# A change to a kernel

A Trainium2 kernel in raw Bass for eight cores. Each change is traced through the code before it is run; then its result is given, and at the end why.

## The inputs

From the reference program:

~~~python
D_MODEL = 1024
BATCH = 4
SEQ = 4096
DEPTH = 1
CHUNK = 64
LEFT_CHUNKS = 8
BAND = (LEFT_CHUNKS + 1) * CHUNK
D_MIX = D_MODEL
D_ATTN = D_MIX // 2
HEAD_DIM = 64
N_HEADS = D_ATTN // HEAD_DIM
D_CONV = D_MIX - D_ATTN
CONV_GROUPS = 8
CONV_WIDTH = 31
MAX_REL = 128
D_FF = 2816
D_IN = 3 * D_ATTN + 2 * D_CONV
EPS = 1e-6
NEG_INF = -1e30
kernel_name = "hymba_conformer_chunk_attn_conv_block"
def setup_inputs(seed: int = 0) -> dict:
    key = jax.random.key(seed)
    ks = jax.random.split(key, 20)
    L = DEPTH
    f32 = jnp.float32
    def normal(k, shape, scale):
        return jax.random.normal(k, shape, f32) * scale
    def gain(k, shape):
        return 1.0 + 0.02 * jax.random.normal(k, shape, f32)
    return {
        "x": jax.random.normal(ks[0], (BATCH, SEQ, D_MODEL), f32),
        "ffn1_norm": gain(ks[1], (L, D_MODEL)),
        "ffn1_gate": normal(ks[2], (L, D_MODEL, D_FF), D_MODEL ** -0.5),
        "ffn1_up": normal(ks[3], (L, D_MODEL, D_FF), D_MODEL ** -0.5),
        "ffn1_down": normal(ks[4], (L, D_FF, D_MODEL), D_FF ** -0.5),
        "mix_norm": gain(ks[5], (L, D_MODEL)),
        "w_in": normal(ks[6], (L, D_MODEL, D_IN), D_MODEL ** -0.5),
        "rel_bias": normal(ks[7], (L, 2 * MAX_REL + 1, N_HEADS), 0.1),
        "dw_kernel": normal(ks[8], (L, CONV_WIDTH, D_CONV), CONV_WIDTH ** -0.5),
        "dw_bias": normal(ks[9], (L, D_CONV), 0.02),
        "conv_ln_g": gain(ks[10], (L, D_CONV)),
        "conv_ln_b": normal(ks[11], (L, D_CONV), 0.02),
        "w_out": normal(ks[12], (L, D_MIX, D_MODEL), D_MIX ** -0.5),
        "ffn2_norm": gain(ks[13], (L, D_MODEL)),
        "ffn2_gate": normal(ks[14], (L, D_MODEL, D_FF), D_MODEL ** -0.5),
        "ffn2_up": normal(ks[15], (L, D_MODEL, D_FF), D_MODEL ** -0.5),
        "ffn2_down": normal(ks[16], (L, D_FF, D_MODEL), D_FF ** -0.5),
        "final_norm": gain(ks[17], (D_MODEL,)),
    }
~~~

## The kernel

This version passes the check below. Parts that the changes do not touch are left out, as marked.

~~~python
import numpy as np
from collections import namedtuple
from contextlib import ExitStack
import concourse.bass as bass
import concourse.mybir as mybir
from concourse.bass_utils import run_bass_kernel_spmd
F32 = mybir.dt.float32
BF16 = mybir.dt.bfloat16
AF = mybir.ActivationFunctionType
ALU = mybir.AluOpType
D = 1024
DFF = 2816
EPS = 1e-6
HALF = [(0, 12), (12, 10)]
CS_GAIN = 0
CS_DWB = 32
CS_LNG = 64
CS_LNB = 96
CS_RB = 128
CS_N = 136
CC_U = 5
CC_S = 0
CC_I = 80 * CC_U
CC_O = CC_I + 128
CC_N = CC_O + 128
C2_N = 80 * (16 - CC_U)
FB = [[[(1, 2, 0), (1, 2, 0)], [(3, 4), (3, 4)]], [[(0, 1, 2), (1, 2)], [(3, 4), (3, 4)]]]
COLS = [[(384, 512), (0, 512), (0, 512), (0, 512), (0, 512)], [(0, 512), (0, 512), (0, 512), (0, 512), (0, 384)]]
OWN = [(1, 2), (3, 4)]
XS = [0, 1, 2, 0, 1]
HS = [0, 1, 2, 0, 2]
KS = [0, 1, 2, 0, 1]
CSTEPS = [(144, 128), (128, 112)]
CFRONT = [(16, 0), (0, 0)]
HIST = 4
TABLES = 4
RAW = [(1, 2), (0, 1, 2)]
CONVS = [[3,3],[2,3]]
AFFINE = [[(3,),(3,)],[(3,),(3,)]]
ENDS = [((0, 256), (256, 512)), ((0, 256), (256, 384))]
STEPS = [
    ([(-1, 0, 512, 0)], (0, 128, 256), (448,)),
    ([(0, 0, 512, 0)], (0, 256, 128), ()),
    ([(-4, 0, 128, 0), (-2, 0, 384, 128)], None, (64, 448)),
    ([(-3, 0, 256, 0), (2, 256, 512, 256)], (256, 512, 128), (192,)),
    ([(3, 384, 512, 0), (1, 128, 512, 128)], (0, 384, 0), ()),
]
STEPS_FRONT = [
    ([(-1, 0, 512, 0)], (0, 128, 256), (448,)),
    ([(0, 0, 512, 0)], (0, 256, 128), ()),
    ([(1, 128, 512, 128)], (128, 384, 128), ()),
    ([(2, 256, 512, 256)], (256, 512, 128), ()),
    ([(3, 384, 512, 0)], (0, 128, 128), ()),
]
STEPS_SHORT = [
    ([(-1, 0, 384, 0)], (0, 128, 256), ()),
    ([(0, 0, 384, 0)], (0, 256, 128), ()),
    ([(-4, 0, 128, 0), (-2, 0, 384, 128)], None, (64, 448)),
    ([(-3, 0, 256, 0), (2, 256, 384, 256)], (256, 384, 128), (192,)),
    ([(1, 128, 384, 128)], (128, 384, 128), ()),
]
def steps_of(part, b):
    if part == 0 and b == 1:
        return STEPS_FRONT
    if part == 1 and b == 4:
        return STEPS_SHORT
    return STEPS
def step_columns(pieces):
    return min(c for _, _, _, c in pieces), max(c + q1 - q0 for _, q0, q1, c in pieces)
def width(part, b):
    return COLS[part][b][1] - COLS[part][b][0]
def blk(b):
    return (b - 1) % 2
ADDED = {(0, 0, 3): 7, (0, 0, 4): 4, (0, 2, 2): 4, (0, 2, 4): 4, (0, 1, 1): 6, (0, 1, 3): 6, (0, 3, 1): 6, (0, 3, 3): 6,
         (1, 0, 2): 4, (1, 0, 3): 7, (1, 0, 4): 4, (1, 2, 2): 4, (1, 2, 4): 4, (1, 1, 1): 6, (1, 1, 3): 6, (1, 3, 1): 6,
         (1, 3, 3): 6}
LAG = 2
EARLY = [[4,4],[4,6]]
AHEAD = [[7, 7], [4, 4]]
SHARE = [[[3, 2, 2, 2], [3, 2, 2, 2]], [[3, 3, 3, 3], [2, 2, 1, 1]]]
SPOTS = [4, 4, 1, 3, 0, 2]
def attention_plan(front, bs, ahead, fill):
    out = []
    steps = [(0, 0, 0)] * front + [(b, j, s) for b in bs for j in range(4) for s in range(5)]
    last = [s == (4 if b > 0 else 0) for b, j, s in steps]
    nq = 0
    def scores(upto):
        nonlocal nq
        while nq < min(upto, len(steps)):
            out.append(("qk",) + steps[nq])
            nq += 1
    scores(2)
    out += ahead
    late = None
    for e in range(len(steps) + LAG + 5):
        k = e - LAG
        if e < len(steps):
            out.append(("ex",) + steps[e])
            out.append(("em",) + steps[e])
        if late is not None and e == late[2] + 2:
            out.append(("nl",) + late[:2])
        if late is not None and e == late[2] + 3:
            out += [("nx",) + late[:2], ("at",) + late[:2]]
            late = None
        if 0 <= k < len(steps) and last[k]:
            out.append(("pv",) + steps[k])
            late = steps[k][:2] + (e,)
            out.append(("oc",) + late[:2])
            scores(e + 3)
            out += fill[k]
        elif 0 <= k < len(steps):
            scores(e + 3)
            out.append(("pv",) + steps[k])
            out += fill[k]
        else:
            scores(e + 3)
    return out
def added(part, w, b):
    return ADDED.get((part, w, b), 0)
def make_plan(part):
    P = []
    fa, fb, fc = FB[part][0][0]
    def gu(f, b, pc, f2):
        if part == 0 and b == 0 and f2 == 1:
            return
        P.append(("gu", f, b, pc, f2))
        taken(f, b, pc, f2)
    def taken(f, b, pc, f2):
        if f == 0 and b in RAW[part]:
            P.extend([("gx", f, b, pc, f2), ("gs", f, b, pc, f2), ("gy", f, b, pc, f2), ("gm", f, b, pc, f2)])
        else:
            P.extend([("gs", f, b, pc, f2), ("gm", f, b, pc, f2)])
    def sq(w, b, *kcs):
        for k in kcs:
            P.append(("sq", w, b, k))
            if 0 < k < added(part, w, b):
                P.append(("sa", w, b, k))
    def st(w, b, *kcs):
        P.extend(("st", w, b, k) for k in kcs if k >= added(part, w, b) - 1)
    def rs(w, b):
        P.append(("rs", w, b))
    def ap(w, b, *kcs):
        P.extend(("ap", w, b, k) for k in kcs)
    def ffn(sb, f):
        bs = FB[part][sb][f]
        if sb == 0 and f == 0:
# ... lines 147 to 195 left out
            for pc in range(3 if part == 1 else 0):
                for f2 in range(2):
                    gu(0, fc, pc, f2)
            first = 3
        elif f == 0:
            u = 0
# ... lines 202 to 220 left out
            for pc in range(3):
                for f2 in range(2):
# ... lines 223 to 225 left out
                    u += 1
            first = 3
        else:
            nb = bs[1]
# ... lines 230 to 239 left out
            gu(1, bs[0], 1, 1)
            front = len(bs) == 3
            for pc in range(2):
                for f2 in range(2):
                    if front and pc == 0:
                        sq(2, 0, *range(4 * f2, 4 * f2 + 4))
                    gu(1, nb, pc, f2)
                    if front and pc == 0:
                        st(2, 0, *range(4 * f2, 4 * f2 + 4))
                    if front and pc == 0 and f2 == 1:
                        rs(2, 0)
                    if front and pc == 1 and f2 == 0:
                        ap(2, 0, *range(8))
            for pc in range(2 if front else 0):
                for f2 in range(2):
                    gu(1, 0, pc, f2)
            first = 2
        for hf, (f0, nf) in enumerate(HALF):
            for pc in range(f0 // 2, (f0 + nf) // 2):
                if pc < first:
                    continue
                for b in bs:
# ... lines 262 to 269 left out
            else:
                last_down(sb, f, [(b,) for b in bs] if len(bs) == 2 else [(1,), (2,), (0,)] if part == 1 else [(1, 0), (2,)])
    def dn(f, b, hf, dg, dm2):
        if part == 0 and b == 0 and dm2 == 0:
            return
        P.append(("dn", f, b, hf, dg, dm2))
        P.append(("rr", f, b, hf, dg, dm2))
# ... lines 277 to 295 left out
    def last_down(sb, f, groups):
# ... lines 297 to 302 left out
        for gi, group in enumerate(groups):
# ... lines 304 to 308 left out
            for i in range(6):
# ... lines 310 to 316 left out
                if i == 0:
                    for a in done:
                        st(nw, a, 6, 7)
                        rs(nw, a)
                behind = len(done) == 2 or (done == (1,) and nw == 3)
                if not behind or i > 0:
                    for b in group:
# ... lines 324 to 326 left out
                if 1 <= i <= 4:
                    n = len(aps) // 4
                    for a, k in aps[n * i - n:n * i]:
                        ap(nw, a, k)
# ... lines 331 to 337 left out
        def stats(n):
            nonlocal k
            for t, i in norm[k:k + n]:
                P.append(("th", t, i))
                if (t, i) == (0, 7):
                    P.append(("rt", 0))
            k += n
# ... lines 345 to 374 left out
    def uc(b, c):
        P.extend([("uc", b, c), ("us", b, c), ("um", b, c)])
    def mix(sb):
        b0, b1 = OWN[sb]
        late = 0 if sb == 0 and part == 1 else b1
        sq(1, late, 6, 7)
        P.append(("uc", b0, 0))
        st(1, late, 6, 7)
        rs(1, late)
        ap(1, late, 0, 1, 2)
        P.extend([("uv", b0, 0), ("us", b0, 0), ("um", b0, 0)])
        ap(1, late, 3, 4, 5)
        uc(b0, 1)
        ap(1, late, 6, 7)
        if sb == 1:
            P.append(("hc",))
        if sb == 1 or part == 0:
            uc(b0, 2)
        tb = [("tb", sb, n) for n in range(TABLES)]
        if sb == 0 and part == 0:
# ... lines 395 to 400 left out
            uc(0, 2)
            P.append(tb[1])
            uc(b0, 3)
            uc(b1, 3)
            P.append(tb[2])
        elif sb == 0:
            uc(b1, 0)
            uc(b1, 1)
            uc(0, 0)
            P.append(("mv", sb, 0))
            uc(b0, 2)
            P.append(tb[0])
            uc(b1, 2)
            uc(0, 2)
            P.append(tb[1])
            uc(b0, 3)
            uc(b1, 3)
            P.append(tb[2])
        else:
            uc(b1, 0)
            uc(b1, 1)
            P.append(("mv", sb, 0))
            P.append(tb[0])
            uc(b1, 2)
            P.append(tb[1])
            uc(b0, 3)
            P.append(tb[2])
            uc(b1, 3)
        P.append(("mv", sb, 1))
        P.extend(tb[3:])
        if sb == 0:
            P.append(("hs",))
        front = 1 if part == 0 and sb == 0 else 0
        later = [(b1, which, j) for which in (1, 0) for j in range(4)]
        later += [(b1, 2, j) for j in range(width(part, b1) // 128)]
        early = later[:EARLY[part][sb]]
        later = later[len(early):]
        keys = [(b0, 1, j) for j in range(4)] + early[:4]
        rest = [(b0, 0, j) for j in range(4)] + [(b0, 2, j) for j in range(4)] + early[4:]
        if front:
            pj = [(0, 1, j) for j in range(4)] + keys
            pj += [x for j in range(4) for x in (rest[j], (0, 0, j))] + [(0, 2, 3)] + rest[4:]
        elif sb == 0:
            pj = [(0, 1, j) for j in range(4)] + keys + rest[:4] + [(0, 2, j) for j in range(4)] + rest[4:]
        else:
            pj = keys + rest
        n = 0
        ln = 0
        done = 0
        for k, g in enumerate(pj):
            P.extend([("pj",) + g + (4 + k % 4, 0), ("pj",) + g + (4 + k % 4, 1)])
            small = front and g[0] == 0
            P.append(("pe",) + g + (1 if n < 16 or small or k >= len(pj) - 3 else (k + 1) % 2,))
            if n == 16 and not small:
                if ln == 0:
                    P.extend([("cx", sb, 14), ("cx", sb, 15), ("lm", sb), ("lr", sb)])
                    norm = norm_pieces(sb)
                    groups = sum(not (front and x[0] == 0) for x in pj[k + 1:])
                else:
                    upto = min(len(norm), -(-len(norm) * ln // groups))
                    P.extend(x for piece in norm[done:upto] for x in piece)
                    done = max(done, upto)
                ln += 1
            for _ in range(0 if k < (3 if front else 1) else 1 if small else CONVS[part][sb]):
                if n < 16:
                    conv(sb, n)
                    n += 1
        P.extend(x for piece in norm[done:] for x in piece)
        P.append(("co", sb))
        fill = [[] for _ in range(42)]
        ahead = []
        places = [-1] * AHEAD[part][sb]
        for pair, n in enumerate(SHARE[part][sb]):
            places += sorted(front + 5 * pair + SPOTS[i] for i in range(n))
        for k, g in enumerate(later):
            for piece in range(2):
                e = places[2 * k + piece]
                at = ahead if e < 0 else fill[e]
                at.append(("pj",) + g + (6 + k % 2, piece))
            at.append(("pe",) + g + (1,))
        for d in range(8):
            fill[front + 22 + 2 * d].append(("wo", b0, d, (4, 5, 6, 7), 6 + d % 2))
            fill[front + 23 + 2 * d] += [("wo", b0, d, (0, 1, 2, 3), 6 + d % 2), ("wr", b0, d, 6 + d % 2)]
        fill[front + 39] += [("sq", 2, b0, k) for k in range(4)]
        P.extend(attention_plan(front, (b0, b1), ahead, fill))
        for d in range(3):
            P.append(("wo", b1, d, (4, 5, 6, 7, 0, 1, 2), d))
            if d == 1:
                st(2, b0, 0, 1, 2, 3)
                sq(2, b0, 4, 5, 6, 7)
        for d in range(3):
            P.extend([("wo", b1, d, (3,), d), ("wr", b1, d, d)])
        st(2, b0, 4, 5, 6, 7)
        rs(2, b0)
        k = 0
        for d in range(3, 8):
            P.append(("wo", b1, d, (4, 5, 6, 7, 0, 1, 2, 3), d % 4))
            n = (1, 2, 1, 2, 1)[d - 3]
            ap(2, b0, *range(k, k + n))
            k += n
            P.append(("wr", b1, d, d % 4))
            if front:
                for d2 in ((0,), (1, 2), (3,), (4, 5), (6, 7))[d - 3]:
                    P.extend([("wo", 0, d2, (4, 5, 6, 7, 0, 1, 2, 3), 4 + d2 % 2), ("wr", 0, d2, 4 + d2 % 2)])
        ap(2, b0, 7)
    def norm_pieces(sb):
        out = []
        for i in range(4):
            out += [[("ls", sb, i)], [("lx", sb, i)]]
            if i > 0:
                out[-2].append(("lc", sb, i - 1))
            if i in AFFINE[part][sb]:
                out.append([("lg", sb, i)])
            elif CFRONT[part][sb]:
                out[-1].append(("lg", sb, i))
        return out + [[("lc", sb, 3)]]
    def conv(sb, n):
        P.extend([("cv", sb, n), ("ce", sb, n), ("cb", sb, n)])
        if n + TABLES < 16:
            P.append(("tb", sb, n + TABLES))
        P.append(("cd", sb, n))
        if n >= 2:
            P.append(("cx", sb, n - 2))
# ... lines 524 to 543 left out
PLANS = [make_plan(part) for part in range(2)]
def sb_of(b):
    return 0 if b < 3 else 1
Programs = namedtuple("Programs", "pe act dve pool sp")
def build_nc():
    nc = bass.Bass("TRN2", target_bir_lowering=False)
    def din(name, shape):
        return nc.dram_tensor(name, list(shape), F32, kind="ExternalInput").ap()
# ... lines 552 to 561 left out
    gmv_d = [[nc.dram_tensor("gmv%d%d" % (sb, i), [128 * 2368], BF16).ap() for i in range(2)] for sb in range(2)]
    cmv_d = [nc.dram_tensor("cmv%d" % sb, [128, 8, 512], BF16).ap() for sb in range(2)]
    cmvM_d = nc.dram_tensor("cmvM", [128, 8, 64], BF16).ap()
    xm_d = nc.dram_tensor("xm", [128, 8, 128], F32).ap()
    part_d = nc.dram_tensor("part", [1, 1], mybir.dt.int32, kind="ExternalInput").ap()
    yout_d = nc.dram_tensor("yout", [5, 128, 4096], F32, kind="ExternalOutput").ap()
    with ExitStack() as es:
        def sb_t(name, shape, dt):
            return es.enter_context(nc.sbuf_tensor(name, list(shape), dt))
        def sem(name):
            return es.enter_context(nc.semaphore(name))
# ... lines 573 to 576 left out
        V = sb_t("V", [128, 3, 4, 4, 192], BF16)
# ... lines 578 to 581 left out
        E = sb_t("E", [128, 8, 384], BF16)
# ... lines 583 to 590 left out
        sp2 = [es.enter_context(nc.psum_tensor("psS%d" % i, [128, 2, 512], F32)) for i in range(2)]
        pso = [es.enter_context(nc.psum_tensor("psO%d" % i, [128, 512], F32)) for i in range(4)]
        ps = [sp2[0][:, 0, :], sp2[0][:, 1, :], sp2[1][:, 0, :], sp2[1][:, 1, :]] + [t[:, :] for t in pso]
        def carve(off, nbytes, dt):
            a = scr[:, off // 4:(off + nbytes) // 4]
            return a if dt is F32 else a.bitcast(dt)
        AT = carve(0, 36864, BF16).rearrange("p (b f t) -> p b f t", b=3, f=12)
# ... lines 598 to 606 left out
        PN = 6
# ... lines 608 to 660 left out
        a_pj = sem("a_pj")
# ... lines 662 to 695 left out
        def program(part):
            PLAN = PLANS[part]
            N = {}
            count = {}
            for it in PLAN:
# ... lines 701 to 707 left out
                key = it
                if kind == "pj":
                    if it[5] == 1:
                        N[it[:4]] = count.get("pj", 0)
                        count["pj"] = count.get("pj", 0) + 1
                    continue
                if kind in ("pe", "wr"):
# ... lines 715 to 724 left out
            SQUARES = [it for it in PLAN if it[0] in ("sq", "sh")]
            def norm_n(w, b):
                return N["rs", w, b]
            def rstd_of(i):
                return sums[:, 0, :] if i == 2 else rstd[:, i % 2, :]
            UNIT = {N[it]: it for it in PLAN if it[0] in ("gu", "uc")}
            def gate_bank_free(h, u):
                if u >= 2 and ("gx",) + UNIT[u - 2][1:] in N:
                    h.wait_ge(v_gx, N[("gx",) + UNIT[u - 2][1:]] + 1)
                elif u >= 2:
                    h.wait_ge(v_pr, u - 1)
            def up_bank_free(h, u):
                if u >= 2 and ("gy",) + UNIT[u - 2][1:] in N:
                    h.wait_ge(v_gy, N[("gy",) + UNIT[u - 2][1:]] + 1)
                elif u >= 2:
                    h.wait_ge(v_pr, u - 1)
            def gate_of(u):
                return second[:, u - 2, :] if u in (2, 3) else tmp[:, u % 2, :]
            def up_done(u):
                return 2 * u + 2 if u > 1 else u + 3
            def gate_done(u):
                return 2 * u + 1 if u > 1 else u + 1
            first_of = FB[part][0][0][0]
            front_of = FB[part][0][0][1]
            def wd(b):
                return width(part, b)
            def by_chunk(flat, n):
                return flat[:, 0:32 * n].rearrange("p (h c t) -> p h c t", h=8, c=4)
            def by_half(flat, n):
                return flat[:, 0:32 * n].rearrange("p (i h c t) -> p i h c t", i=2, h=8, c=2)
# ... lines 755 to 759 left out
            def unit_sums(sb, n0, n1):
                n = 2 * csteps[sb]
                if n0 < cunits[sb]:
                    flat = acc[sb][:, n0 * n:n1 * n]
                else:
                    flat = accM[:, (n0 - cunits[sb]) * n:(n1 - cunits[sb]) * n]
                return flat.rearrange("p (r t) -> p r t", t=csteps[sb])
            def sums_of(sb, i):
                n0, n1, k = 4 * i, 4 * i + 4, cunits[sb]
                return [unit_sums(sb, a, b) for a, b in ((n0, min(n1, k)), (max(n0, k), n1)) if a < b]
            def kept(sb, n):
                m = 4 * csteps[sb]
                i = n % ckept[sb]
                return cbl[:, i * m:(i + 1) * m].rearrange("p (i r t) -> p i r t", i=2, r=2)
            def hidden(f, b, kc):
                if part == 0 and b == 0 and f == 1:
                    return hM[:, kc // 2, kc % 2, :]
                return hb[:, HS[b], kc, COLS[part][b][0]:COLS[part][b][1]]
            def resid(f, b, kc):
                if part == 0 and b == 0 and f == 1:
                    return xM[:, kc, :]
                return xres[:, XS[b], kc, COLS[part][b][0]:COLS[part][b][1]]
            def tiles(b):
                return range(COLS[part][b][0] // 128, COLS[part][b][1] // 128)
            def squares_free(h, q):
                key = SQUARES[q]
                if key[0] == "sq" and key[3] < added(part, key[1], key[2]) - 1:
                    h.wait_ge(v_sa, N["sa", key[1], key[2], max(key[3], 1)] + 1)
                else:
                    h.wait_ge(st_mm, N[("st" if key[0] == "sq" else "th",) + key[1:]] + 1)
            def end_chunk(i):
                return (i + 2) % 8
            for i in range(6):
                N["dn", 1, 4, 1, 1 + i // 2, i % 2] = N["dh", i, 1]
            def query(b, j):
                return qM[:, j, :] if b == 0 else qT[:, blk(b), j, 0:wd(b)]
            def evac(h, key):
                key = ("pe",) + key
                h.wait_ge(a_pj if N[key + ("by",)] == "pea" else v_pj, N[key] + 1)
            GU_LOADS = []
            D_LOADS = []
            GU_FREE = []
            D_FREE = []
            for sb in range(2):
                b0, b1 = OWN[sb]
                for f in range(2):
                    GU_LOADS += [wgu_d[f][i] for i in range(11)]
# ... lines 807 to 810 left out
                    if f == 0:
                        GU_LOADS += [win_d[i] for i in range(5)] + [wout_d[i] for i in range(2)]
                        GU_FREE += [(pr_mm, 2 * (N["uc", b1, c] + 1)) for c in (1, 3)]
                        GU_FREE += [(pj_mm, N["pj", b1, which, tiles(b1)[-1] if which == 2 else 3] + 1)
                                    for which in (1, 0, 2)]
                        GU_FREE += [(wo_mm, N["wo", 0 if part == 0 and sb == 0 else b1, d] + 1) for d in (3, 7)]
            GU_SB = 29
            def gu_at(sb, f, pc):
                return GU_SB * sb + 18 * f + pc
            def gu_wait(h, p):
                h.wait_ge(s_gu[p % 3], 16 * (p // 3 + (p % 3 > 0)))
            def d_wait(h, p):
                h.wait_ge(s_d[p % 3], 16 * (p // 3 + 1))
            def d_buf(p):
                if p % 3 == 2:
                    return gP[:, 0:3072]
                return dr[:, (p % 3) * 3072:(p % 3 + 1) * 3072]
            def values(slot, tt):
                return V[:, slot, tt, :, :].rearrange("p j (x d) -> p j x d", x=3)[:, :, 0:3:2, :]
            def key_tile(b, m):
                return (KS[b - 1], m + 4) if m < 0 else (KS[b], m)
            def pe(h):
                seen = set()
                def first(*key):
                    new = key not in seen
                    seen.add(key)
                    return new
                h.wait_ge(v_set, 1)
                for it in PLAN:
# ... lines 840 to 843 left out
                    elif kind == "st":
                        w, b, kc = it[1:]
                        i = norm_n(w, b)
                        bank = 6 + i % 2
                        n = added(part, w, b)
                        if kc == max(n - 1, 0):
# ... lines 850 to 855 left out
                        else:
                            h.wait_ge(a_sq, N["sq", w, b, kc] + 1)
                        h.matmul(ps[bank][:, 0:wd(b)], lhsT=onesS[:, :], rhs=sq[:, N["sq", w, b, kc] % 4, 0:wd(b)],
                                 start=(kc == max(n - 1, 0)),
                                 stop=(kc == 7)).then_inc(st_mm, 1)
                    elif kind in ("gu", "gv"):
                        f, b, pc, f2 = it[1:]
                        sb = sb_of(b)
                        u = N["gu", f, b, pc, f2]
                        p = gu_at(sb, f, pc)
                        wv = gur[:, p % 3, :].rearrange("p (u k c) -> p u k c", u=2, k=8)
                        if p > 1 and first("gl", p):
                            gu_wait(h, p)
                        if f == 1 and b == OWN[sb][0] and pc == 0:
                            h.wait_ge(v_wr, N["wr", OWN[sb][1], 5 + 2 * f2] + 1)
                        new = first("gu", f, b)
                        i = norm_n(0 if f == 0 else 2, b)
                        if p == 0 and b == first_of:
# ... lines 874 to 900 left out
                        for half in (1,) if kind == "gv" else (0,) if ("gv",) + it[1:] in N else (0, 1):
                            if half == 0:
                                gate_bank_free(h, u)
                            else:
                                up_bank_free(h, u)
                            if p == 1 and first("gl", p, half):
                                if half == 0:
                                    h.wait_ge(s_g1, 16)
# ... lines 909 to 916 left out
                    elif kind == "dn":
                        f, b, hf, dg, dm2 = it[1:]
                        sb = sb_of(b)
                        f0, nf = HALF[hf]
                        w = N[it]
                        p = sb * 16 + f * 8 + hf * 4 + dg
                        wv = d_buf(p)[:, 0:nf * 256].rearrange("p (f c) -> p f c", f=nf)
                        if first("dl", p):
                            d_wait(h, p)
                        if first("dn", f, b, hf):
                            h.wait_ge(v_pr, N["gu", f, b, (f0 + nf) // 2 - 1, 1] + 1)
                        if f == 1 and hf == 0 and dg == 0 and dm2 == 0:
# ... lines 929 to 931 left out
                        if w >= 2:
                            h.wait_ge(v_rr, w - 1)
                        a = FB[part][sb][f].index(b)
                        if part == 0 and b == 0:
                            for dm in range(2):
# ... lines 937 to 946 left out
                    elif kind == "dh":
# ... lines 948 to 952 left out
                        wv = d_buf(p)[:, 0:nf * 256].rearrange("p (f c) -> p f c", f=nf)
                        if first("dl", p):
                            d_wait(h, p)
                        h.wait_ge(v_rr, w - 1)
# ... lines 957 to 969 left out
                    elif kind in ("uc", "uv"):
                        b, c = it[1:]
                        sb = sb_of(b)
                        u = N["uc", b, c]
                        p = gu_at(sb, 0, 11 + c // 2)
                        wv = gur[:, p % 3, :].rearrange("p (k c) -> p k c", k=8)
                        if first("gl", p):
                            gu_wait(h, p)
                        h.wait_ge(v_pr, u - 1)
                        new = first("uc", b)
                        c0 = 448 if part == 1 and b == 0 else COLS[part][b][0]
                        c1 = COLS[part][b][1]
# ... lines 982 to 994 left out
                        for ab in (1,) if kind == "uv" else (0,) if ("uv",) + it[1:] in N else (0, 1):
# ... lines 996 to 1001 left out
                            mm.then_inc(pr_mm, 1)
                    elif kind == "pj":
                        b, which, j, bank, piece = it[1:]
                        sb = sb_of(b)
                        p = gu_at(sb, 0, (14, 13, 15)[which])
                        wv = gur[:, p % 3, :].rearrange("p (k c) -> p k c", k=8)
                        if first("gl", p):
                            gu_wait(h, p)
                        if first("pj", b):
                            h.wait_ge(v_ap, 8 * (norm_n(1, b) + 1))
                        n = N[it[:4]]
                        if piece == 1:
                            pass
                        elif first("pjb", sb, bank):
                            if bank < 6:
                                h.wait_ge(v_rr, DN_BEFORE[sb])
                            else:
                                h.wait_ge(a_ln, norm_n(1, 4 if sb == 1 else 2 if part == 0 else 0) + 1)
                        else:
                            evac(h, PJ_USED[n])
                        for kc in range(4 * piece, 4 * piece + 4):
                            if which < 2:
                                mm = h.matmul(ps[bank][:, 0:wd(b)], lhsT=wv[:, kc, j * 128:(j + 1) * 128],
                                              rhs=hidden(0, b, kc), start=(kc == 0), stop=(kc == 7))
                            else:
                                mm = h.matmul(ps[bank], lhsT=hb[:, HS[b], kc, j * 128:(j + 1) * 128],
                                              rhs=wv[:, kc, :], start=(kc == 0), stop=(kc == 7))
                        if piece == 1:
                            mm.then_inc(pj_mm, 1)
                    elif kind == "qk":
                        b, j, s = it[1:]
                        sb = sb_of(b)
                        e = N[it]
                        if s == 0:
                            for jj in (j,) if b > 0 else range(4):
                                evac(h, (b, 0, jj))
                                evac(h, (b, 1, jj))
                        if j == 0 and s == 0 and b != OWN[sb][1]:
                            h.wait_ge(v_lm, 4 * (sb + 1))
                        if e >= 2:
                            h.wait_ge(a_ex, e - 1)
                        for hd in range(2):
                            po = hd * 64
                            if b == 0:
                                for jj in range(4):
                                    mm = h.matmul(sp2[e % 2][:, hd, jj * 128:(jj + 1) * 128],
                                                  lhsT=kT[po:po + 64, 0, jj, 384:512], rhs=qM[po:po + 64, jj, :],
                                                  start=True, stop=True, skip_group_check=True)
                                continue
                            for m, q0, q1, c0 in steps_of(part, b)[s][0]:
                                slot, tt = key_tile(b, m)
                                mm = h.matmul(sp2[e % 2][:, hd, c0:c0 + q1 - q0],
                                              lhsT=kT[po:po + 64, slot, j, tt * 128:(tt + 1) * 128],
                                              rhs=qT[po:po + 64, blk(b), j, q0:q1], start=True, stop=True,
                                              skip_group_check=True)
                        mm.then_inc(qk_mm, 1)
                    elif kind == "pv":
                        b, j, s = it[1:]
                        h.wait_ge(v_em, N["em", b, j, s] + 1)
                        a = N["oc", b, j]
                        if j == 0:
                            for tt in tiles(b) if b == 0 else [m for m, _, _, _ in steps_of(part, b)[s][0] if m >= 0]:
                                evac(h, (b, 2, tt))
                        pb = Pt[N["ex", b, j, s] % PN]
                        for hd in range(2):
                            if s == 0 and a >= 1:
                                h.wait_ge(v_oc, 2 * a - 1 + hd)
                            if b == 0:
                                for jj in range(4):
                                    mm = h.matmul(ps[4 + hd][:, jj * 128:(jj + 1) * 128],
                                                  lhsT=V[:, 0, 3, jj, hd * 64:hd * 64 + 128],
                                                  rhs=pb[:, hd, jj * 128:(jj + 1) * 128], start=True, stop=True,
                                                  skip_group_check=True)
                                continue
                            for m, q0, q1, c0 in steps_of(part, b)[s][0]:
                                slot, tt = key_tile(b, m)
                                mm = h.matmul(ps[4 + hd][:, q0:q1], lhsT=V[:, slot, tt, j, hd * 64:hd * 64 + 128],
                                              rhs=pb[:, hd, c0:c0 + q1 - q0], start=(s == 0), stop=(s == 4), skip_group_check=True)
                        mm.then_inc(pv_mm, 1)
                    elif kind == "cv":
                        sb, n = it[1:]
                        k = N[it]
                        c, q = n // 4, n % 4
                        steps = csteps[sb]
                        h.wait_ge(v_tb, k + 1)
                        if n in (0, 8):
                            h.wait_ge(s_gp[n // 8], 16 * (sb + 1))
                        if n == 0:
                            h.wait_ge(v_pr, N["um", OWN[sb][1], 3] + 1)
                        if n >= 2:
                            h.wait_ge(a_ce, k - 1)
                        for r in range(2):
                            for d in range(5):
                                mm = h.matmul(ps[n % 2][:, r * steps:(r + 1) * steps], lhsT=tbl[:, n % TABLES, 5 * r + d, :],
                                              rhs=by_half(gP, HIST + steps)[:, c // 2, 2 * q + r, c % 2, HIST - d:HIST + steps - d],
                                              start=(d == 0), stop=(d == 4), skip_group_check=True)
                        mm.then_inc(cv_mm, 1)
                    elif kind == "cx":
                        sb, n = it[1:]
                        k = N[it]
                        h.wait_ge(a_cb, k + 1)
                        h.wait_ge(v_cd, k + 1)
                        for r in range(2):
                            mm = h.matmul(ps[2][:, 0:2 * csteps[sb]], lhsT=onesC, rhs=kept(sb, n)[:, :, r, :],
                                          start=(n == 0 and r == 0), stop=(n == 15 and r == 1))
                        mm.then_inc(cx_mm, 1)
                    elif kind == "wo":
                        b, d, kcs, bank = it[1:]
                        sb = sb_of(b)
                        p = gu_at(sb, 0, 16 + d // 4)
                        wv = gur[:, p % 3, :].rearrange("p (k c) -> p k c", k=8)
                        if first("gl", p):
                            gu_wait(h, p)
                        if first("wo", b):
                            if b == 0:
                                h.wait_ge(s_cm, 16)
                            else:
                                h.wait_ge(s_co, 16 * (sb + 1))
                            if b == OWN[sb][0]:
                                for tt in tiles(OWN[sb][1])[-2:]:
                                    evac(h, (OWN[sb][1], 2, tt))
                        if kcs[0] == 4:
                            if b == 0:
                                if d < 2:
                                    h.wait_ge(v_oc, 2 * (N["oc", 2, 3] + 1))
                                else:
                                    h.wait_ge(v_wr, N["wr", 0, d - 2] + 1)
                            elif blk(b) == 0 and d >= 2:
                                h.wait_ge(v_wr, N["wr", b, d - 2] + 1)
                            elif blk(b) == 1 and d < 4:
                                h.wait_ge(a_ex, N["ex", b, 3, 4] + 1)
                            elif blk(b) == 1:
                                h.wait_ge(v_wr, N["wr", b, d - 4] + 1)
                        for kc in kcs:
                            if kc < 4 and first("coA", b, kc):
                                h.wait_ge(v_at, 2 * (N["at", b, 0 if b == 0 else kc] + 1))
                            if kc < 4:
                                rhs = coAM[:, kc, :, :] if b == 0 else coA[:, blk(b), kc, 0:wd(b)]
                            elif b == 0:
                                rhs = coM[:, :, kc - 4, :].rearrange("p h (k t) -> p k h t", k=2)
                            else:
                                rhs = by_chunk(coC[sb], cmain[sb])[:, :, kc - 4, blk(b) * 64:blk(b) * 64 + wd(b) // 8].rearrange(
                                    "p h (k t) -> p k h t", k=wd(b) // 64)
                            mm = h.matmul(ps[bank][:, 0:wd(b)], lhsT=wv[:, kc, (d % 4) * 128:(d % 4 + 1) * 128], rhs=rhs,
                                          start=(kc == 4), stop=(kc == 3))
                        if kcs[-1] == 3:
                            mm.then_inc(wo_mm, 1)
            TH0 = [0, 6]
            TH1 = [7, 5]
            PJ_USED = {}
            used = {}
            for it in PLAN:
                if it[0] == "pj" and it[5] == 0:
                    PJ_USED[N[it[:4]]] = used.get(it[4])
                    used[it[4]] = it[1:4]
            DN_BEFORE = [N["rr", 0, 2 if part == 0 else 0, 1, 3, 1] + 1, N["rr", 0, 4, 1, 3, 1] + 1]
            def act(h):
                h.wait_ge(v_set, 1)
                tl = 0
                for it in PLAN:
                    kind = it[0]
                    if kind == "tl":
                        if tl:
                            h.wait_ge(a_tl, tl)
                        tl += 1
                        h.activation(out=tiny[:, 1:2], in_=tiny[:, 0:1], func=AF.Ln).then_inc(a_tl, 1)
                    elif kind == "ts":
                        h.wait_ge(a_tl, tl)
                        tl += 1
                        h.activation(out=tiny[:, 1:2], in_=tiny[:, 0:1], func=AF.Silu).then_inc(a_tl, 1)
                    elif kind == "sq":
                        w, b, kc = it[1:]
                        q = N[it]
                        if w == 0:
                            h.wait_ge(s_x[XS[b]][kc // 2], 16 * (sb_of(b) + 1))
                        elif w == 2:
                            h.wait_ge(v_wr, N["wr", b, kc] + 1)
                        else:
                            h.wait_ge(v_rr, N["rr", w // 2, b, 1, kc // 2, 1 if part == 0 and b == 0 else kc % 2] + 1)
                        if q >= 4:
                            squares_free(h, q - 4)
                        h.activation(out=sq[:, q % 4, 0:wd(b)], in_=resid(w // 2, b, kc), func=AF.Square).then_inc(a_sq, 1)
                    elif kind == "sh":
                        t, k = it[1:]
                        q = N[it]
                        if k < 6:
                            h.wait_ge(v_rr, N["rh", k, t] + 1)
                        else:
                            h.wait_ge(v_rr, N["rr", 1, 4, 1, 0, k - 6] + 1)
                        squares_free(h, q - 4)
                        t0, t1 = ENDS[part][t]
                        h.activation(out=sq[:, q % 4, 0:t1 - t0], in_=xres[:, XS[4], end_chunk(k), t0:t1],
                                     func=AF.Square).then_inc(a_sq, 1)
                    elif kind == "rt":
                        t = it[1]
                        i = N[it]
                        t0, t1 = ENDS[part][t]
                        rt = rstd[:, N["rt", 0] % 2, t0:t1]
                        h.wait_ge(st_mm, N["th", t, TH1[t]] + 1)
                        h.wait_ge(v_ap, 8 * (N["rt", 0] - 1))
                        h.activation(out=rt, in_=ps[6 + i % 2][:, 0:t1 - t0], func=AF.Ln, bias=EPS).then_inc(a_ln, 1)
                        h.wait_ge(a_ln, i + 1)
# ... lines 1204 to 1239 left out
                    elif kind == "pe":
                        b, which, j, k = it[1:]
                        if k % 2:
                            continue
                        bank = PJ_BANK[b, which, j]
                        h.wait_ge(pj_mm, N["pj", b, which, j] + 1)
                        if part == 0 and b == 3 and which == 2:
                            for p in range(2):
                                h.wait_ge(s_om[p], 16)
                        if which == 0:
                            h.mul(out=query(b, j), in_=ps[bank][:, 0:wd(b)], mul=0.125).then_inc(a_pj, 1)
                        elif which == 1:
                            h.copy(out=kT[:, KS[b], j, COLS[part][b][0]:COLS[part][b][1]],
                                   in_=ps[bank][:, 0:wd(b)]).then_inc(a_pj, 1)
                        else:
                            h.copy(out=values(KS[b], j),
                                   in_=ps[bank].rearrange("p (j h d) -> p j h d", j=4, h=2)).then_inc(a_pj, 1)
                    elif kind == "ex":
                        b, j, s = it[1:]
                        e = N[it]
# ... lines 1260 to 1333 left out
            PJ_BANK = {it[1:4]: it[4] for it in PLAN if it[0] == "pj"}
            def dve(h):
# ... lines 1336 to 1341 left out
                for it in PLAN:
# ... lines 1343 to 1382 left out
                    elif kind == "gm":
# ... lines 1384 to 1386 left out
                        if f == 0 and b in RAW[part]:
                            h.wait_ge(v_gy, N[("gy",) + it[1:]] + 1)
                            h.wait_ge(a_pr, u + 1)
                            h.tensor_tensor(out=AT[:, FB[part][0][f].index(b), ft, :], in0=raw_up[:, u % 2, :],
                                            in1=gate_of(u), op=ALU.mult).then_inc(v_pr, 1)
                            continue
                        h.wait_ge(pr_mm, 2 * u + 2)
                        h.wait_ge(a_pr, u + 1)
                        if part == 0 and b == 0:
                            h.tensor_tensor(out=AT[:, FB[part][0][f].index(0), ft:ft + 2, 0:128],
                                            in0=ps[2 * (u % 2) + 1][:, 0:256].rearrange("p (f t) -> p f t", f=2),
                                            in1=tmp[:, u % 2, 0:256].rearrange("p (f t) -> p f t", f=2),
                                            op=ALU.mult).then_inc(v_pr, 1)
                            continue
                        h.tensor_tensor(out=AT[:, FB[part][sb_of(b)][f].index(b), ft, 0:wd(b)], in0=ps[2 * (u % 2) + 1][:, 0:wd(b)],
                                        in1=tmp[:, u % 2, 0:wd(b)], op=ALU.mult).then_inc(v_pr, 1)
                    elif kind == "sa":
# ... lines 1404 to 1445 left out
                    elif kind == "um":
# ... lines 1447 to 1457 left out
                        else:
                            gv = by_half(g, HIST + csteps[sb_of(b)])[:, c // 2]
                            t0 = HIST if b == 0 else HIST + cfront[sb_of(b)] + blk(b) * 64
                            nk = wd(b) // 64
                            if part == 0 and b == 0:
# ... lines 1463 to 1514 left out
                    elif kind == "pe":
                        b, which, j, k = it[1:]
                        if k % 2 == 0:
                            continue
                        bank = PJ_BANK[b, which, j]
                        h.wait_ge(pj_mm, N["pj", b, which, j] + 1)
                        if which == 0:
                            h.tensor_scalar(out=query(b, j), in0=ps[bank][:, 0:wd(b)], scalar1=0.125, scalar2=None,
                                            op0=ALU.mult).then_inc(v_pj, 1)
                        elif which == 1:
                            h.tensor_copy(out=kT[:, KS[b], j, COLS[part][b][0]:COLS[part][b][1]],
                                          in_=ps[bank][:, 0:wd(b)]).then_inc(v_pj, 1)
                        else:
                            h.tensor_copy(out=values(KS[b], j),
                                          in_=ps[bank].rearrange("p (j h d) -> p j h d", j=4, h=2)).then_inc(v_pj, 1)
                    elif kind == "em":
                        b, j, s = it[1:]
                        e = N[it]
# ... lines 1533 to 1547 left out
                    elif kind == "oc":
                        b, j = it[1:]
                        a = N[it]
                        n = 512 if b == 0 else wd(b)
                        h.wait_ge(pv_mm, N["pv", b, j, 0 if b == 0 else 4] + 1)
                        if a >= 1:
                            h.wait_ge(v_at, 2 * a)
# ... lines 1555 to 1626 left out
                    elif kind == "wr":
                        b, d, bank = it[1:]
                        xo = resid(1, b, d)
                        if b == 0 and d == 0:
                            h.wait_ge(s_xm, 16)
                        h.wait_ge(wo_mm, N["wo", b, d] + 1)
                        h.tensor_tensor(out=xo, in0=ps[bank][:, 0:wd(b)], in1=xo, op=ALU.add).then_inc(v_wr, 1)
            def pool(h):
                gi, di = 1, 0
# ... lines 1636 to 1648 left out
                def d_load(p):
                    src, cols = D_LOADS[p]
                    if p >= 3:
                        h.wait_ge(*D_FREE[p - 3])
                    if p in (8, 24):
                        h.wait_ge(cv_mm, 16 * (p // 16 + 1))
                    h.dma_start(out=d_buf(p)[:, 0:cols], in_=src).then_inc(s_d[p % 3], 16)
                def gu_loads(n):
                    nonlocal gi
                    for _ in range(n):
                        if gi < 2 * GU_SB:
                            gu_load(gi)
                            gi += 1
                def d_loads(n):
                    nonlocal di
                    for _ in range(n):
                        if di < len(D_LOADS):
                            d_load(di)
                            di += 1
# ... lines 1668 to 1687 left out
                def load(b, *parts):
                    c0, c1 = COLS[part][b]
                    for p in parts:
                        h.dma_start(out=xres[:, XS[b], 2 * p:2 * p + 2, c0:c1],
                                    in_=xin_d[b, :, 1024 * p:1024 * (p + 1)].rearrange("p (k t) -> p k t", k=2)[:, :, c0:c1]
                                    ).then_inc(s_x[XS[b]][p], 16)
# ... lines 1694 to 1785 left out
            def _(h):
                with h.If(h.value_load(part_d[0:1, 0:1]) == 0):
                    programs[0].pe(h)
                with h.Else():
                    programs[1].pe(h)
            @block.scalar
            def _(h):
                with h.If(h.value_load(part_d[0:1, 0:1]) == 0):
                    programs[0].act(h)
                with h.Else():
                    programs[1].act(h)
            @block.vector
            def _(h):
                with h.If(h.value_load(part_d[0:1, 0:1]) == 0):
                    programs[0].dve(h)
                with h.Else():
                    programs[1].dve(h)
            @block.gpsimd
            def _(h):
                with h.If(h.value_load(part_d[0:1, 0:1]) == 0):
                    programs[0].pool(h)
                with h.Else():
                    programs[1].pool(h)
            @block.sync
            def _(h):
                with h.If(h.value_load(part_d[0:1, 0:1]) == 0):
                    programs[0].sp(h)
                with h.Else():
                    programs[1].sp(h)
    return nc
def _prep_shared(inp):
# ... lines 1817 to 1860 left out
    S = np.zeros((16, 8, 32, 40), f)
# ... lines 1862 to 1866 left out
    S = S.reshape(128, 1280)
    cc[:, CC_S:CC_S + 80 * CC_U] = S[:, 0:80 * CC_U]
    cc[:, CC_I:CC_I + 128] = np.repeat(np.repeat(np.eye(16, dtype=f), 8, axis=0), 8, axis=1)
    cc[:, CC_O:CC_O + 128] = np.tile(np.eye(8, dtype=f), (16, 16)) / 512
# ... lines 1871 to 1885 left out
def _place(n):
    t = np.arange(n)
    tok = np.empty(n, np.int64)
    tok[(t // 64) * 64 + (t % 8) * 8 + (t % 64) // 8] = t
    return tok
# ... lines 1891 to 1911 left out
_NC_CACHE = {}
# ... lines 1913 to 1932 left out
~~~

## The check

Each version is built for the chip and then run in the instruction-level simulator with its race detector on. The run must end, and the outputs must be finite and agree with the reference within bounds. A version can fail by a data race, a semaphore race, a deadlock, NaN or inf, wrong values, a read of memory that it has not written, or a refusal by the build. The simulator fills memory that was never written with NaN and refuses most reads of bytes that still belong to an earlier tile. The race detector takes semaphore waits and drains, with what follows from them, as order. Queue order serves between TensorE's matmuls and transposes, except in the row-tile case below; on another engine it does not order a compute instruction's write after an earlier compute instruction's read, whatever the distance. It also counts as data races, when nothing orders them, two engines on one PSUM bank and 32-partition quadrant, reads included; two matmuls from different row tiles of one tiling mode into one bank and quadrant; and two Pool instructions in which different Q7 cores both read or both write the same 16 partitions, the cores being counted from each operand's start partition. A wait on an engine's compute instruction covers its earlier compute instructions. Most reads of SBUF or PSUM bytes last written under another tensor's name are refused, padding included.

## Change 1, to the kernel above

~~~diff
--- before.py
+++ after.py
@@ -75,6 +75,7 @@
          (1, 0, 2): 4, (1, 0, 3): 7, (1, 0, 4): 4, (1, 2, 2): 4, (1, 2, 4): 4, (1, 1, 1): 6, (1, 1, 3): 6, (1, 3, 1): 6,
          (1, 3, 3): 6}
 LAG = 2
+PRE = 2
 EARLY = [[4,4],[4,6]]
 AHEAD = [[7, 7], [4, 4]]
 SHARE = [[[3, 2, 2, 2], [3, 2, 2, 2]], [[3, 3, 3, 3], [2, 2, 1, 1]]]
@@ -89,12 +90,13 @@
         while nq < min(upto, len(steps)):
             out.append(("qk",) + steps[nq])
             nq += 1
-    scores(2)
+    nq = PRE
+    scores(PRE + 2)
     out += ahead
     late = None
     for e in range(len(steps) + LAG + 5):
         k = e - LAG
-        if e < len(steps):
+        if PRE <= e < len(steps):
             out.append(("ex",) + steps[e])
             out.append(("em",) + steps[e])
         if late is not None and e == late[2] + 2:
@@ -444,6 +446,8 @@
             pj = [(0, 1, j) for j in range(4)] + keys + rest[:4] + [(0, 2, j) for j in range(4)] + rest[4:]
         else:
             pj = keys + rest
+        sooner = ([(0, 0, 0)] * front + [(b0, 0, s) for s in range(PRE)])[:PRE]
+        state = 0
         n = 0
         ln = 0
         done = 0
@@ -461,6 +465,12 @@
                     P.extend(x for piece in norm[done:upto] for x in piece)
                     done = max(done, upto)
                 ln += 1
+            if ln >= 3 and k > pj.index((0, 0, 3) if front else (b0, 0, 0)):
+                if state == 0:
+                    P.extend((kind,) + x for x in sooner for kind in ("qk", "ex"))
+                if state == 1:
+                    P.extend(("em",) + x for x in sooner)
+                state += 1
             for _ in range(0 if k < (3 if front else 1) else 1 if small else CONVS[part][sb]):
                 if n < 16:
                     conv(sb, n)
@@ -1059,6 +1069,9 @@
                         b, j, s = it[1:]
                         h.wait_ge(v_em, N["em", b, j, s] + 1)
                         a = N["oc", b, j]
+                        if first("pv", sb_of(b)):
+                            for bank in (4, 5):
+                                evac(h, PJ_LAST[sb_of(b), bank])
                         if j == 0:
                             for tt in tiles(b) if b == 0 else [m for m, _, _, _ in steps_of(part, b)[s][0] if m >= 0]:
                                 evac(h, (b, 2, tt))
@@ -1148,12 +1161,13 @@
                             mm.then_inc(wo_mm, 1)
             TH0 = [0, 6]
             TH1 = [7, 5]
-            PJ_USED = {}
+            PJ_USED, PJ_LAST = {}, {}
             used = {}
             for it in PLAN:
                 if it[0] == "pj" and it[5] == 0:
                     PJ_USED[N[it[:4]]] = used.get(it[4])
                     used[it[4]] = it[1:4]
+                    PJ_LAST[sb_of(it[1]), it[4]] = it[1:4]
             DN_BEFORE = [N["rr", 0, 2 if part == 0 else 0, 1, 3, 1] + 1, N["rr", 0, 4, 1, 3, 1] + 1]
             def act(h):
                 h.wait_ge(v_set, 1)
~~~

### Trace

1. The diff by hunk.
 - `PRE = 2` is a new constant.
 - `attention_plan` starts with `nq = PRE`, emits `scores(PRE + 2)`, and emits `ex`/`em` only for `PRE <= e`.
 - `mix` builds `sooner`, the first two steps, and a counter `state`.
 - The projection loop emits qk and ex of both steps at one `k`, and their em at the next. It touches `sp2` (banks 0 to 3), `Pt`, `qk_mm`, `a_ex` and `v_em`.
 - PE's `pv` gains, at the first pv of each `sb`, `evac` waits on the last projections in banks 4 and 5.
 - `PJ_LAST` records those projections.

2. Does every step get emitted exactly once and in order? Part 0, sb 0 has steps `(0,0,0),(1,0,0),(1,0,1),...`, and `sooner` = `[(0,0,0)] + [(1,0,0),(1,0,1)]` cut to 2. That equals `steps[0:2]`. For front = 0, `sooner` is `(b0,0,0),(b0,0,1)`, also `steps[0:2]`. `attention_plan` then continues with qk 2 and 3. At e = 2 it emits ex 2 and em 2, then k = 0 takes pv 0. qk 3 waits `a_ex >= 2`, met by the two early ex. So N for qk, ex and em keeps its old values, and indices into `sp2[e % 2]` and `Pt[... % PN]` are unchanged.

3. When does the block fire, and does `state` reach 2?
 - Part 0, sb 0: CONVS 3. One conv at k = 3, three each at k = 4 to 8, so n = 16 after k = 8. At k = 9 ln becomes 1 and at k = 11 it is 3. `pj.index((0,0,3))` is 19, so qk and ex fall at k = 20, em at k = 21; the list has 25 entries.
 - Part 0, sb 1: n = 16 after k = 6, ln is 3 at k = 9, and the index of `(3,0,0)` is 8. It fires at 9 and 10, of 16 entries.
 - Part 1, sb 0: two convs from k = 1, n = 16 after k = 8. `(1,0,0)` is at 12, so it fires at 13 and 14, of 24.
 - Part 1, sb 1: it fires at 9 and 10, of 18.
 Both states are always reached.

4. Are the operands of the early qk written? Part 0, sb 0: qk `(0,0,0)` evacs `(0,0,jj)` at k = 13, 15, 17, 19 and `(0,1,jj)` at k = 0 to 3, all earlier in the plan. qk `(1,0,0)` evacs `(1,0,0)` at k = 12 and `(1,1,0)` at k = 4. Its piece `(-1,0,512,0)` reads kT tile 3 of block 0, evacuated at k = 3. Part 1, sb 0: piece −1 needs `(0,1,0)` (j = 0) at k = 0. That pe has `1 if n < 16`, so it is on DVE, as is `(1,1,0)` at k = 4, whose wait covers it. In sb 1, tile −1 belongs to block 2, finished in sb 0; `(3,0,0)` at k = 8 has flag 9 % 2 = 1, DVE, ahead of the block.

5. PSUM banks 0 to 3: conv writes `ps[n % 2]`, cx writes `ps[2]`. Could qk 0 hit a bank still being read? The qk keeps `h.wait_ge(v_lm, 4 * (sb + 1))`, since its b is not `OWN[sb][1]`. `lm` enters the plan after cx 15, and cx 15 waits `a_cb` and `v_cd` of unit 15. So, if `lm` waits for `cx_mm`, the conv banks are drained first. The bodies of `lm`, `lr` and `ls` are left out, so whether anything after the counted increments reads bank 2 is not visible. The printed wait is the one that guarded the same banks before.

6. In part 0, sb 1, e starts at 41 (1 + 40 steps), so `sp2[1]` comes first and then `sp2[0]`. `a_ex >= 40` covers ex 39, the last ex to use `sp2[1]`; qk 42 waits 41, covering ex 40. Both come from sb 0, so no cycle.

7. Could early qk close a cycle? On PE at k = 20 it waits for DVE evacs at k <= 19 and for `v_lm` from k = 9. The corresponding projections precede it on PE. ACT's ex waits for qk, and its pe of k = 21 comes after. DVE reaches em at k = 21, when qk and ex are already issued. Nothing printed points forward. If `v_lm` were instead counted by the four `ls` pieces, `ls 3` in part 0, sb 0 would come at k = 21. The DVE would reach it after pe 20, whose matmul precedes qk, and pe 21 has flag 22 % 2 = 0, on ACT. The name and the count fit `lm` better, and its body is not shown.

8. What did the late em formerly order for pv? The old em 0 followed every pe of the projection loop on DVE, and through ex every one on ACT. The new pv wait must replace that for banks 4 and 5. Part 0, sb 0: last uses k = 24 (bank 4) and k = 21 (bank 5). Part 1, sb 0: k = 20 and 21. `evac(h, PJ_LAST[...])` waits on whichever engine did it, through the `"by"` entry. `PJ_LAST` is filled before the programs' functions are called, and the later projections use `6 + k % 2`, so keys for banks 4 and 5 hold the loop's last ones. Bank reuse closes.

9. Is the V operand covered too? pv at j = 0 evacs only tiles with m >= 0, and s = 0 has m = −1 alone. Part 1, sb 0: m = −1 reads values of `(0,2,3)`, written at k = 19 with flag 20 % 2 = 0, on ACT. The early ex at k = 13 no longer comes after it, so em does not cover it. The new evacs are k = 20 (flag 21 % 2, DVE) and k = 21 (`k >= len(pj) - 3`, DVE), which leave ACT open. Does PE wait on it elsewhere? Projection k = 23 uses bank 7, last used at k = 19, and `evac(h, PJ_USED[n])` waits for that very evacuation on `a_pj`. Likewise k = 21 waits for 17 (ACT) and k = 22 for 18. `(0,2,0)` at k = 16 is awaited by k = 20. Part 0's b = 0 evacs `(0,2,3)` itself. In sb 1 the m < 0 tiles of block 3 are old values of block 2.

10. Does anything else lean on em order? `oc` waits for `pv_mm`, and `first("pv", ...)` uses its own key. The `wo` waits name `a_ex` and evacs with unchanged numbers. Fill positions use k and `front`, also unchanged.

11. Early ex and em write `Pt` while the norm pieces `ls`, `lx`, `lg`, `lc` still run. Where `Pt` and `acc` lie is left out, as are the bodies of ex and em. Conv tables and `kept` data would be finished, since qk follows cx 15 through `v_lm` and ex follows qk. Only `acc` or norm scratch sharing bytes with `Pt`, or a wait of ex on the norm's end, would break it. No printed line shows either.

12. Weighing: counts, banks 4 and 5, V tiles and key tiles close on printed lines. The riskiest new access is pv 0 reading V tile `(0,2,3)` in part 1, closed by `evac(h, PJ_USED[n])` at projection 23. After it comes qk into bank 2, held by `v_lm`. Remaining doubt is a race in unseen norm code or a `Pt` overlap. The forecast is a pass.

Verdict before the run: it passes the check (chance of passing: 70 in 100).

### Result

The version passed the check.

## Why change 1 passed

A near version failed with a data race:

~~~text
PsumBankConflict: PSUM bank conflict (core 0): PE WRITE(psO1) and the earlier Activation READ(psO1) both use PSUM bank 5, partitions 0-31, and nothing orders them: the earlier instruction is Activation instruction #202 and engine PE is only synchronized with Activation instructions through #201.
Prior Instruction I-17691 : ACT TensorCopy out=[dt.bfloat16@V_set+3072:[[9216, 128], [192, 4], [128, 2], [1, 64]]] in=[dt.float32@psO1_set:[[512, 128], [1, 512]]]  update:S[a_pj]++1
[cut]
~~~

From that version to this one:

~~~diff
--- before.py
+++ after.py
@@ -1070,4 +1070,7 @@
                         h.wait_ge(v_em, N["em", b, j, s] + 1)
                         a = N["oc", b, j]
+                        if first("pv", sb_of(b)):
+                            for bank in (4, 5):
+                                evac(h, PJ_LAST[sb_of(b), bank])
                         if j == 0:
                             for tt in tiles(b) if b == 0 else [m for m, _, _, _ in steps_of(part, b)[s][0] if m >= 0]:
@@ -1159,5 +1162,5 @@
             TH0 = [0, 6]
             TH1 = [7, 5]
-            PJ_USED = {}
+            PJ_USED, PJ_LAST = {}, {}
             used = {}
             for it in PLAN:
@@ -1165,4 +1168,5 @@
                     PJ_USED[N[it[:4]]] = used.get(it[4])
                     used[it[4]] = it[1:4]
+                    PJ_LAST[sb_of(it[1]), it[4]] = it[1:4]
             DN_BEFORE = [N["rr", 0, 2 if part == 0 else 0, 1, 3, 1] + 1, N["rr", 0, 4, 1, 3, 1] + 1]
             def act(h):
~~~

The place most easily broken is part 0, sb 0. Its last bank 5 projection is `(1, 2, 0)` at k = 21. The flag `(k + 1) % 2` is 0, so ACT evacuates it. The early ex of both steps now sit at k = 20, ahead of that evacuation on ACT, so em 0 no longer implies it.

Because `(0,0,0)` ends its group, `attention_plan` emits its pv before `scores(e + 3)`. The next wait on a later ex, in qk 4, therefore comes too late. `ahead` projections wait only for evacuations on DVE. What remains is `evac(h, PJ_LAST[sb_of(b), bank])`, which here waits on `a_pj`.

The near version lacks that line. Its message shows PE writing psO1, bank 5, against an ACT read that increments `a_pj`, Activation #202, with PE synchronized only through #201. The prior instruction writes V at +3072, which in elements is slot 1, tile 0, likely `values(KS[1], 0)`. The rule that two engines on one bank and quadrant need order comes from the check, and the Trainium skill's PSUM page agrees.

V is safe as well: pv 0 waits for `(0, 2, 3)` in part 0. In part 1, projection 23 waits for its evacuation through `evac(h, PJ_USED[n])`.

On a chip. No chip run of this version is shown, and a pass in the simulator leaves that open.

The trace in hindsight. The forecast was right. Step 8 decided it: the early em stops ordering the evacuations, the last bank 5 use is k = 21, and the new `evac` restores the order. The near version's message confirms that gap. Recounted, one detail is false: step 4 says that in part 0 the piece −1 of qk `(1,0,0)` reads a key tile evacuated at k = 3. With j = 0 it reads what `(0,1,0)` writes, evacuated at k = 0, which is still earlier, so the verdict does not change.

Step 12 ranked the V tile in part 1 as riskiest, while the near run broke on bank 5 in what is likely part 0; step 8 had already closed that. Steps 5, 7 and 11 rested on left-out bodies of `lm`, `ls`, ex and em. The pass settles, in the simulator, the doubts on bank 2, a cycle through `v_lm` and a `Pt` overlap.

To carry over. When exponentials are moved ahead of projection evacuations on the same engine, list each PSUM bank whose reuse was ordered only through them, and check that semaphore waits or drains, with what follows from them, still order the matmul reusing it after the evacuation, for example a wait on the evacuation's own semaphore or on a later compute instruction of that engine.
